# A change to a kernel

A Trainium2 kernel in raw Bass. Each change is traced through the code before it is run; then its result is given, and at the end why.

## The inputs

From the reference program:

~~~python
D_MODEL = 1024
BATCH = 1
SEQ = 128
DEPTH = 4
DEC_BATCH = 1
DEC_SEQ = 256
PAST_LEN = 128
GRID_W = 64
N_MIXERS = 3
N_ATTN_LAYERS = (DEPTH + 2) // 3
N_POOL_LAYERS = (DEPTH + 1) // 3
N_RET_LAYERS = DEPTH // 3
HEAD_DIM = 128
N_HEADS = D_MODEL // HEAD_DIM
N_KV_HEADS = 2
Q_BLOCK = 128
ROPE_THETA = 10000.0
POOL_WINDOWS = (2, 4, 8, 16)
POOL_GROUP = D_MODEL // 4
RET_HEADS = 8
RET_DK = D_MODEL // RET_HEADS
RET_DV = 2 * RET_DK
RET_CHUNK = 128
N_GROUPS = 4
EXPERTS_PER_GROUP = 4
N_EXPERTS = N_GROUPS * EXPERTS_PER_GROUP
D_EXPERT = 256
TOP_K_IN_GROUP = 2
EPS = 1e-6
kernel_name = 'hybrid_diffusion_trunk_step'
~~~

The reference program's inputs, by name, type and shape:

~~~text
x_prompt: float32 [1, 128, 1024]
x_sample: float32 [1, 256, 1024]
cache_k: float32 [1, 2, 128, 2, 128]
cache_v: float32 [1, 2, 128, 2, 128]
state_ret: float32 [1, 1, 2, 8, 128, 256]
c: float32 [1, 1024]
c_ctx: float32 [1024]
norm1: float32 [4, 1024]
norm2: float32 [4, 1024]
w_ada: float32 [4, 1024, 6144]
b_ada: float32 [4, 6144]
attn_w_qkv: float32 [2, 1024, 1536]
attn_q_norm: float32 [2, 128]
attn_k_norm: float32 [2, 128]
attn_w_o: float32 [2, 1024, 1024]
pool_w: float32 [1, 4, 256, 256]
pool_scale: float32 [1, 1024]
ret_w_in: float32 [1, 1024, 6144]
ret_decay_logit: float32 [1, 2, 8]
ret_norm: float32 [1, 2048]
ret_w_out: float32 [1, 2048, 1024]
moe_w_router_g: float32 [4, 1024, 4]
moe_b_router_g: float32 [4, 4]
moe_w_router_e: float32 [4, 1024, 16]
moe_b_router_e: float32 [4, 16]
moe_w_gate: float32 [4, 16, 1024, 256]
moe_w_up: float32 [4, 16, 1024, 256]
moe_w_down: float32 [4, 16, 256, 1024]
norm_f: float32 [1024]
~~~

## The kernel

This version passes the check below. Parts that the changes do not touch are left out, as marked.

~~~python
from contextlib import ExitStack
import numpy as np
D = 1024
KD = D // 128
SEQ, DEC, PAST = 128, 256, 128
TILES = (SEQ + DEC) // 128
T = TILES * 128
COND = (0, 1, 1)
DEPTH = 4
HEADS, KV, HD = 8, 2, 128
NQKV = (HEADS + 2 * KV) * HD
NQK = HEADS + KV
RH, RK, RV = 8, 128, 256
GROUPS, PER = 4, 4
EXPERTS = GROUPS * PER
# ... lines 16 to 21 left out
QUADS = 6
UNITS = 4 * QUADS
STEPS = (T - CAP + SUB - 1) // SUB
EPS = 1e-6
ADA_N = 384
# ... lines 27 to 32 left out
def shape_constants():
    p = np.arange(128, dtype=np.float32)
    ident = np.eye(128, dtype=np.float32)
# ... lines 36 to 52 left out
    scale = np.float32(RK ** -0.5)
# ... lines 54 to 57 left out
    inv = np.float32(10000.0) ** (-np.arange(nf, dtype=np.float32) / np.float32(nf))
# ... lines 59 to 63 left out
    def less_mean(n, win):
        s = np.arange(n)
        lo, hi = np.clip(s - win // 2, 0, n), np.clip(s + win - win // 2, 0, n)
# ... lines 67 to 80 left out
def build_trunk(nc, A, O, depth=DEPTH):
# ... lines 82 to 84 left out
    ALU, ACT, AX = mybir.AluOpType, mybir.ActivationFunctionType, mybir.AxisListType
    ds = bass.ds
    PE, V, S, G = nc.tensor, nc.vector, nc.scalar, nc.gpsimd
    size = lambda shape: 4 * int(np.prod(shape))
    top = [-(-nc.sbuf_base // 64) * 64]
    def place(name, shape, dt=F, at=None):
# ... lines 91 to 98 left out
    panel = [keep(f"panel{i}", [KD, 512]) for i in range(4)]
# ... lines 100 to 102 left out
    dn2_at = dn_at + 2 * size([2, D])
# ... lines 104 to 134 left out
    def region(*items, start=base):
        out, at = [], start
        for name, shape, *dt in items:
            t, at = place(name, shape, *(dt or [F]), at=at)
            out.append(t)
        assert at <= nc.sbuf_usable_end, (at, nc.sbuf_usable_end)
        return out, at
    (xs_in, hT), mix0 = region(("x_scaled_in", [TILES, D]), ("hT", [KD, T]))
    (xs_mid,), _ = region(("x_scaled_mid", [TILES, D]), start=mix0 + size([NQKV]))
    def x_scaled(n, t):
        return xs_in[:, (0, 2, 1)[t], :] if n % 2 == 0 else xs_mid[:, t, :]
    (qkv, kT, ckv, rope), att0 = region(
# ... lines 147 to 153 stand in the diff
    (sqv, ropet), _ = region(("qk_sq", [NQK * HD]), ("rope_t", [NQK * HD]), start=dn2_at)
    (oT, qT), _ = region(("oT", [HEADS, T]), ("qT", [HEADS, T]))
    (pool_m,), _ = region(("pool_table", [4, 2 * SPAN]), start=mix0 + 2 * size([TILES, D]))
    (yTo, rMT), dn_end = region(("yT_odd", [RH, T]), ("ret_mask", [RH, 128]), start=dn2_at)
    assert dn_end <= dn2_at + 2 * size([2, D])
    (rqT, rkT), tmp_end = region(("ret_qT", [T]), ("ret_kT", [T]), start=tmp_at)
    assert tmp_end <= tmp_at + size([2, 512])
    (rqkv, rg, rkd, rqf, rqb, rST, rs0, rs1, rso, rof, kret), _ = region(
# ... lines 162 to 164 left out
        ("ret_o", [TILES, RV]), ("k_ret_sb", [6 * 128 + 2]), start=mix0)
    (rsm,), _ = region(("ret_small", [192]), start=small_at)
    rq, rk, rv = rqkv[:, :, 0:RK], rqkv[:, :, RK:2 * RK], rqkv[:, :, 2 * RK:512]
    (rnorm, rdf, rdb), dn_end = region(("ret_gain", [RH, RV]), ("ret_dec_f", [RH, 128]), ("ret_dec_b", [RH, 128]),
                                       start=dn_at)
    assert dn_end <= dn_at + 2 * size([2, D])
    (yTe,), _ = region(("yT_even", [RH, T]))
# ... lines 172 to 175 left out
    (hlo, hhi), _ = region(("h_lo", [TILES, D], R), ("h_hi", [TILES, D], R), start=mix0)
    (silu, act, actT), small_end = region(("silu", [FE]), ("act", [FE]), ("actT", [2, SLOTS]), start=small_at)
    assert small_end <= small_at + size([3 * FE])
    (gdiff, grow), _ = region(("gate_difference", [D]), ("gate_of_slot", [D]), start=gate_at)
# ... lines 180 to 182 left out
    (ofin,), _ = region(("y_final", [TILES, D]), start=mix0)
# ... lines 184 to 188 left out
    ident, tri, iota = kb[:, 0:128], kb[:, 128:256], kb[:, 256:384]
    sel = kb[:, 384:386]
    tie = kb[:, 386:390]
    at = 390
    caps, at = kb[:, at:at + QUADS - 1], at + QUADS - 1
    hpow, quad, at = kb[:, at:at + 32], kb[:, at + 32:at + 64], at + 64
    steps, at = kb[:, at:at + STEPS], at + STEPS
    lower, at = kb[:, at:at + EXPERTS * EXPERTS].rearrange("p (a b) -> p a b", a=EXPERTS), at + EXPERTS * EXPERTS
    unit_first, at = kb[:, at:at + UNITS], at + UNITS
    slot0, past0, at = kb[:, at:at + EXPERTS], kb[:, at + EXPERTS:at + 2 * EXPERTS], at + 2 * EXPERTS
    in_cap, in_sub = kb[:, at:at + 1], kb[:, at + 1:at + 2]
    biasT = vT[:, 96:288]
    ps = [nc.alloc_psum_tensor(f"bank{i}", [128, 512], F) for i in range(8)]
    sems = {}
    def sem(name):
        if name not in sems:
            sems[name] = nc.alloc_semaphore(name)
        return sems[name]
# ... lines 207 to 210 left out
    WOVEN = STATIC_ADA - 5
    STACKS = ((0, 2), (2, FIRST_ADA), (FIRST_ADA, WIDE_P), (WIDE_P, 2 * WIDE_P), (2 * WIDE_P, WOVEN), (WOVEN, STATIC_ADA))
    woven = ((15, 16), (17, 18), (19,), (20, 21), (22,), (23,), (24,), (25,))
    first_panel = {}
    prj_base = {}
# ... lines 216 to 219 left out
        prj_base[l] = prj
# ... lines 221 to 230 left out
    LATE = [i for i in range(4) if i != first_panel["mix", 1] % 2]
    def released(s):
# ... lines 233 to 236 left out
            return sem("proj_done"), prj_base[l] + TILES * (i + 1)
        if kind == "pool":
            return sem("proj_done"), prj_base[l] + 2 * TILES
# ... lines 240 to 243 left out
        return sem("proj_done"), prj_base[l] + TILES * (i // 2 + 1)
    def panel_landed(eng, s, i=0, per=0):
        eng.wait_ge(sem(f"panel_landed{s % 2}"), 48 * (s // 2 + 1) + i * (48 * per // 2))
    ada_w = A["w_ada"].rearrange("l (k p) n -> l p k n", p=128)
    qkv_w = A["attn_w_qkv"].rearrange("l (k p) n -> l p k n", p=128)
# ... lines 249 to 259 left out
    def squares(n, t, low=False):
        done = TILES * n + TILES * (n // 2)
        if n % 2 == 0:
            return done + t + 1
        if n // 2 % 3 == 1:
            return done + t + 1 + (0 if low else TILES)
        return done + 2 * t + (1 if low else 2)
# ... lines 267 to 280 left out
            self.n, self.base = self.kept + times * self.per, 0
    block = nc.Block()
    ctx = ExitStack()
    ctx.enter_context(block)
    def load_panel(sp, s, src_of, i=0, per=0):
        dst = panel[s % 2]
# ... lines 287 to 292 stand in the diff
            if l < 3:
                return lambda d: [(d[:, KD // 2 * half:KD // 2 * (half + 1), :],
# ... lines 295 to 301 stand in the diff
            pw = A["pool_w"][a].rearrange("g (c p) n -> p (g c) n", p=128)
            return lambda d: [(d[:, :, 0:256], pw)]
        if kind == "rout":
            return lambda d: [(d[:, :, :], rout_w[0, :, (i % 2) * 8:(i % 2) * 8 + 8, (i // 2) * 512:(i // 2) * 512 + 512])]
        raise ValueError(kind)
    def ret_qkv_source(h):
# ... lines 308 to 319 left out
    def load_down(sp, l, e, slot, landed):
        sp.dma_start(dn_ring[slot][:], at_e(dn_w, l, e).rearrange("p (c n) -> p c n", n=D)).then_inc(sem(landed), 16)
# ... lines 322 to 331 left out
    def _(sp):
        def load_ada(idx):
# ... lines 334 to 337 left out
            for (d, a), by in zip(parts, (16, 32)):
                sp.dma_start(d, a).then_inc(sem(f"panel_landed{idx}" if idx < 2 else f"ada_landed{(idx - 2) % 3}"), by)
# ... lines 340 to 346 left out
        def load_gates(l):
            sp.wait_ge(sem("gate_rows_stored"), 16 * (l - 1))
            for into, v, name in ((gate_bc, 0, "mixer_gate_landed"), (moe_gate, 1, "moe_gate_landed")):
                sp.dma_start(into[:], gate_rows[v:v + 1].broadcast_to([128, 2, D])).then_inc(sem(name), 16)
# ... lines 351 to 488 left out
        sp.wait_ge(sem("cache_stored"), 32 * ((depth + 2) // 3))
        atleast(sp, "state_stored", 16 * RH)
    QKV_BANKS = ((0, 2, 4), (5, 6, 3), (0, 1, 2))
    def pe_turn(pe, n, t):
        for half, scaled in enumerate(("xs_dve", "xs_act")):
            pe.wait_ge(sem(scaled), TILES * n + t + 1)
            for k in range(4):
                at = half * 512 + k * 128
                last = PE.transpose(ps[2 * t + half][:, k * 128:(k + 1) * 128], x_scaled(n, t)[:, at:at + 128], ident)
            last.then_inc(sem("hT_ps"), 1)
# ... lines 499 to 501 left out
    def pe_hT(pe, n, t):
        pe.wait_ge(sem("hT_dve"), TILES * n + t + 1)
        pe.wait_ge(sem("hT_act"), TILES * n + t + 1)
# ... lines 505 to 534 left out
    def pe_static_product(pe, idx):
# ... lines 536 to 539 left out
        src = panel[idx] if idx < 2 else ada_ring[(idx - 2) % 3] if idx < WOVEN else panel[LATE[(idx - 2) % 3]]
        i, (lo, hi) = [(i, s) for i, s in enumerate(STACKS) if s[0] <= idx < s[1]][0]
        at = 30 - 2 * (idx - lo)
# ... lines 543 to 554 left out
    def pe_project(pe, s, t, nk, lhs, bank):
        for k in range(nk):
            last = PE.matmul(ps[bank][:], lhs(k, t), panel[s % 2][:, k, :], start=k == 0, stop=k == nk - 1)
        last.then_inc(sem("proj_done"), 1)
    def pe_attention(pe, l):
# ... lines 560 to 565 left out
                    pe.wait_ge(sem("qkT_sb"), done + 1 - len(banks))
# ... lines 567 to 570 left out
                last.then_inc(sem("qkT_ps"), 1)
# ... lines 572 to 586 left out
                project_k(t, KD // 2, KD).then_inc(sem("proj_done"), 1)
# ... lines 588 to 591 left out
                pe.wait_ge(sem("qkv_sb"), 9 * a + 3)
# ... lines 593 to 601 left out
        pe.wait_ge(sem("qkv_sb"), 9 * a + 6)
        if l == 0:
            pe_static_columns(pe, 2)
        pe.wait_ge(sem("cache_landed"), 32 * (a + 1))
        pe.wait_ge(sem("qk_ready"), 3 * TILES * a + 2 * TILES)
# ... lines 607 to 609 left out
            pe.wait_ge(sem("qkv_sb"), 9 * a + 9)
# ... lines 611 to 617 left out
        pe.wait_ge(sem("qk_ready"), 3 * TILES * (a + 1))
        turn(range(HEADS, NQK), (0, 1))
        pe.wait_ge(sem("qkT_sb"), NQK * (a + 1))
        def scores(h):
            b0, g = 2 * (h % 2), h // (HEADS // KV)
            if h >= 2:
                pe.wait_ge(sem("prob"), 3 * (HEADS * a + h - 1))
            PE.matmul(ps[b0][:, 0:128], qT[:, h, 0:128], kT[:, g, 0:128], start=True, stop=True)
            PE.matmul(ps[b0][:, 128:512], qT[:, h, 128:256], kT[:, g, 128:512], start=True, stop=True)
            PE.matmul(ps[b0 + 1][:, 0:384], qT[:, h, 256:384], kT[:, g, 128:512], start=True, stop=True)\
                .then_inc(sem("scores"), 1)
        def turn_probs(h):
            n = HEADS * a + h
            pe.wait_ge(sem("prob_norm"), n + 1)
            if h:
                pe.wait_ge(sem("probT_sb"), 2 * n)
            for c in range(7):
                last = PE.transpose(ps[4 + c // 4][:, (c % 4) * 128:(c % 4) * 128 + 128],
                                    prob[:, h % 2, c * 128:(c + 1) * 128], ident)
                if c in (3, 6):
                    last.then_inc(sem("probT_ps"), 1)
        def outputs(h):
            g = h // (HEADS // KV)
            n = HEADS * a + h
            pe.wait_ge(sem("probT_sb"), 2 * (n + 1))
            if h:
                pe.wait_ge(sem("oT_sb"), n)
            v = lambda t: qkv[:, t, (NQK + g) * HD:(NQK + g + 1) * HD]
            cv = ckv[:, 1, g * HD:(g + 1) * HD]
            b = ps[6]
            PE.matmul(b[:, 0:128], v(0), probT[:, h % 2, 0:128], start=True, stop=True)
            for t in (1, 2):
                for c, vals in enumerate((cv, v(1), v(2))):
                    at = 128 + (t - 1) * 384 + c * 128
                    last = PE.matmul(b[:, t * 128:(t + 1) * 128], vals, probT[:, h % 2, at:at + 128],
                                     start=c == 0, stop=c == 2)
            last.then_inc(sem("oT_ps"), 1)
# ... lines 655 to 659 left out
        for h in range(HEADS):
# ... lines 661 to 670 left out
            outputs(h)
            if l == 0 and h == 6:
                pe_static_product(pe, woven[h][0])
        for i in range(3, 5):
            panel_landed(pe, f + i)
            if i == 3:
                pe.wait_ge(sem("oT_sb"), HEADS * (a + 1))
            for t in range(TILES):
                if (i, t) == (4, 2):
                    pe_turn(pe, 2 * l + 1, 0)
                pe_project(pe, f + i, t, HEADS, lambda k, t: oT[:, k, t * 128:(t + 1) * 128], (0 if i == 3 else 3) + t)
                if l == 0 and 3 * (i - 3) + t < 5:
# ... lines 683 to 688 stand in the diff
        xs = x_scaled(n, t)
        if t == 1:
            pe.wait_ge(sem("moe_added"), TILES * l)
        for half, scaled in enumerate(("xs_dve", "xs_act")):
            pe.wait_ge(sem(scaled), TILES * n + t + 1)
            for k in range(4 * half, 4 * half + 4):
                lhs, g = xs[:, k * 128:(k + 1) * 128], k // 2
                if t == 0:
                    for lo, at in ((0, 0), (64, SPAN + REACH + 64)):
                        last = PE.matmul(ps[half][:, k % 4 * 128 + lo:k % 4 * 128 + lo + 64], lhs, pool_m[:, g, at:at + 64],
# ... lines 699 to 710 left out
    def pe_pool(pe, l):
# ... lines 712 to 719 left out
        for i, bank in enumerate((0, 1, 4)):
            pe_broadcast(bank, 2, i // 2, i % 2).then_inc(sem("gate_ps"), 1)
# ... lines 722 to 744 left out
                last.then_inc(sem("proj_done"), 1)
        pe_static_columns(pe, 5)
        pe_turn(pe, 2 * l + 1, 0)
    def pe_retention(pe, l):
# ... lines 749 to 777 left out
        def mix(h):
# ... lines 779 to 822 left out
        def output(half, part):
            s = f + 2 * RH + 2 * half + part
            panel_landed(pe, s)
            for t in range(TILES):
                if (half, part, t) == (1, 1, 2):
                    pe_turn(pe, 2 * l + 1, 0)
                for k in range(8):
                    src = (yTe, yTo)[k % 2]
# ... lines 831 to 834 left out
                    last.then_inc(sem("proj_done"), 1)
# ... lines 836 to 901 left out
    def pe_gathered_T(half):
        for k in range(4):
            at = half * 512 + k * 128
# ... lines 905 to 1036 left out
    def _(pe):
# ... lines 1038 to 1043 left out
        for t in range(TILES):
            pe_turn(pe, 0, t)
# ... lines 1046 to 1048 left out
        passes = []
        for l in range(depth):
            if l:
                if l > 1:
                    pe_keep_busy(pe, 6)
                if l % 3 != 1:
# ... lines 1055 to 1061 stand in the diff
            for q in range(ROWS):
                pe_row(pe, l, q, passes)
            more_quads(pe, lambda n, p: pe_more(pe, n), passes, l)
            pe.sem_inc(sem("quads_done"), 1)
            pe.wait_ge(sem("unit_PT_sb"), l + 1)
            pe_scatter(pe, lpart, ybuf[:, 0, :], lambda half: pe.wait_ge(sem("row_y"), 2 * ROWS * (l + 1) - 1 + half), "unit_sum")
        for half in range(2):
            for q in range(4):
                last = PE.matmul(ps[6 + half][:, q * 128:(q + 1) * 128],
                                 vT[:, 72 + 4 * half + q:73 + 4 * half + q].broadcast_to([128, 128]), ident,
# ... lines 1072 to 1078 left out
    def _(dve):
        step = Order(dve, "dve_step")
        def finish_mods(l, which, ready, lo=0, hi=KD):
            for v in which:
                out, raw = mods[:, v * KD + lo:v * KD + hi, :], mraw[:, l, v * KD + lo:v * KD + hi, :]
                if v in (1, 4):
                    at = (0 if v == 1 else 32) + l * KD
# ... lines 1086 to 1093 left out
        def collect(i):
            lo, hi = STACKS[i]
# ... lines 1096 to 1098 left out
            raw, bias = mraw[:, l, q, :].rearrange("p (n c) o -> p n c o", c=4), biasT[:, b].rearrange("p (n c) -> p n c", c=4)
            if i < 2:
                raw = mraw[:, 0, 0:16, :].rearrange("p (n b c) o -> p n b c o", b=2, c=4)[:, :, i]
                bias = biasT[:, 0:16].rearrange("p (n b c) -> p n b c", b=2, c=4)[:, :, i]
# ... lines 1103 to 1165 left out
                dve.wait_ge(sem("proj_done"), b + m + 1)
# ... lines 1167 to 1193 left out
        def attention(l):
            a = l // 3
            sums = stat[:, 0:30].rearrange("p (h t) -> p h t", t=TILES)
            means = stat[:, 32:62]
            rs = stat[:, 64:94].rearrange("p (h t) -> p h t", t=TILES)
            dve.wait_ge(sem("attn_landed"), 64 * (a + 1))
            for i, (h0, h1) in enumerate(((0, 4), (4, 8), (8, NQK))):
                o, nh = slice(h0 * HD, h1 * HD), h1 - h0
# ... lines 1202 to 1205 left out
                def squares(t):
                    dve.wait_ge(sem("qkv_sb"), 9 * a + max(3 * i + t + 1, TILES if l == 0 else 0))
                    step(V.tensor_tensor(sqv[:, o], qkv[:, t, o], qkv[:, t, o], ALU.mult))
                    step(V.tensor_reduce(sums[:, h0:h1, t], sqv[:, o].rearrange("p (h d) -> p h d", d=HD), AX.X, ALU.add))
                if whole:
                    for t in range(TILES):
                        squares(t)
                    V.tensor_scalar(stat[:, 32 + 3 * h0:32 + 3 * h1], stat[:, 3 * h0:3 * h1], 1.0 / HD, EPS, ALU.mult, ALU.add)\
                        .then_inc(sem("qk_ms"), 1)
                    dve.wait_ge(sem("qk_rstd"), 5 * a + i + 1)
                for t in range(TILES):
                    if not whole:
                        squares(t)
                        V.tensor_scalar(alone(means)[:, h0:h1, t], sums[:, h0:h1, t], 1.0 / HD, EPS, ALU.mult, ALU.add)\
                            .then_inc(sem("qk_ms"), 1)
                        dve.wait_ge(sem("qk_rstd"), 5 * a + 3 + t)
                    qk3 = qkv[:, t, o].rearrange("p (h d) -> p h d", d=HD)
                    step(V.tensor_tensor(qk3, qk3, rs[:, h0:h1, t:t + 1].broadcast_to([128, nh, HD]), ALU.mult))
                    last = V.tensor_tensor(qk3, qk3, gqk[:, h0 // HEADS, :].unsqueeze(1).broadcast_to([128, nh, HD]), ALU.mult)
                    if t == 0:
                        last.then_inc(sem("qk_ready"), 1)
                        continue
                    step(last)
                    x5 = qkv[:, t, o].rearrange("p (h a b f) -> p h a b f", h=nh, a=2, b=2)
                    r5 = ropet[:, o].rearrange("p (h a b f) -> p h a b f", h=nh, a=2, b=2)
                    tab = rope[:, t - 1, :].rearrange("p (s a b f) -> p s a b f", s=2, a=2, b=2)
# ... lines 1232 to 1237 left out
                    V.tensor_tensor(qkv[:, t, o], qkv[:, t, o], ropet[:, o], ALU.add).then_inc(sem("qk_ready"), 1)
                    dve.wait_ge(sem("qk_ready"), 9 * a + 3 * i + t + 1)
            mx = stat[:, 0:12].rearrange("p (b c) -> p b c", b=4)
            den = stat[:, 12:24].rearrange("p (b c) -> p b c", b=4)
            inv = stat[:, 24:30].rearrange("p (b c) -> p b c", b=2)
            def maxima(h):
                n, b0 = HEADS * a + h, 2 * (h % 2)
                units = (ps[b0][:, 0:128], ps[b0][:, 128:512], ps[b0 + 1][:, 0:384])
                dve.wait_ge(sem("scores"), n + 1)
                for u, src in enumerate(units):
                    last = V.tensor_reduce(mx[:, h % 2, u:u + 1], src, AX.X, ALU.max)
                step(last)
                V.tensor_scalar(mx[:, 2 + h % 2, :], mx[:, h % 2, :], -float(HD) ** -0.5, None, ALU.mult).then_inc(sem("neg_max"), 1)
            def normalise(h):
                dve.wait_ge(sem("prob"), 3 * (HEADS * a + h + 1))
                step(V.reciprocal(inv[:, h % 2, :], den[:, h % 2, :]))
                for u, (lo, hi) in enumerate(((0, 128), (128, 512), (512, 896))):
                    last = V.tensor_scalar(prob[:, h % 2, lo:hi], prob[:, h % 2, lo:hi], inv[:, h % 2, u:u + 1], None, ALU.mult)
                last.then_inc(sem("prob_norm"), 1)
            maxima(0)
            maxima(1)
            normalise(0)
            for h in range(HEADS):
                if h + 1 < HEADS:
# ... lines 1262 to 1267 stand in the diff
            dve.wait_ge(sem("ret_const"), 32)
            z = rsm[:, 0:16]
            neg, e1, w, w2, acc, lg = (rsm[:, 16 * i:16 * i + 16] for i in range(1, 7))
            step(V.tensor_scalar(neg, z, -1.0, None, ALU.mult))
            V.tensor_tensor(neg, z, neg, ALU.min).then_inc(sem("decay_steps"), 1)
            dve.wait_ge(sem("mask_exp"), 1)
            step(V.tensor_scalar(w, e1, 2.0, None, ALU.add))
            step(V.reciprocal(w, w))
# ... lines 1276 to 1289 left out
        def retention(l):
# ... lines 1291 to 1296 left out
            def panel_terms(h, lo, hi):
                for i in range(lo, hi):
                    j, k, o = i // 16, i % 16 // 2, i % 2
                    src, out = panel[2 + j][:, k, 0:ADA_N], ada_sum[:, o, j * ADA_N:(j + 1) * ADA_N]
# ... lines 1301 to 1397 left out
                dve.wait_ge(sem("cache_stored"), 32 * (l // 3 + 1))
# ... lines 1399 to 1429 left out
        def units(l):
# ... lines 1431 to 1548 left out
        def place(j, table, u, units_n, signal, from_n=0):
# ... lines 1550 to 1702 left out
        passes = []
        for l in range(depth):
            if l == 0:
                collect(0)
                finish_mods(0, (0, 1), 1, 0, KD // 2)
                for t in range(TILES):
# ... lines 1709 to 1717 stand in the diff
                collect(4)
            route(l)
            place(0, rt[:, 192:240].rearrange("p (t e) -> p t e", t=TILES), 0, 2, "row_P", 1)
            low_part(l, 0, 2)
            for t in range(TILES):
                low_part(l, 1, t)
# ... lines 1724 to 1755 left out
    def _(act_e):
# ... lines 1757 to 1783 left out
        def evacuate(l, sub, t, lo=4, hi=KD):
# ... lines 1785 to 1788 left out
            for k in range(lo, hi):
                last = S.activation(hT_out(k, t), ps[2 * t + 1][:, (k - 4) * 128:(k - 3) * 128], ACT.Identity,
                                    bias=mod_col(3 * sub, k, c), scale=mod_col(1 + 3 * sub, k, c))
            if hi == KD:
                last.then_inc(sem("hT_act"), 1)
        def norm(l, sub):
# ... lines 1795 to 1801 left out
            for what, t in order.split():
# ... lines 1803 to 1820 left out
                elif what == "v":
                    e.wait_ge(sem("hT_ps"), 2 * TILES * n + 3 + t)
                    for k in range(2 * t, 2 * t + 2):
                        last = S.activation(hT[:, k, SEQ:T], ps[POOL_BANKS[t]][:, k % 2 * DEC:k % 2 * DEC + DEC], ACT.Copy,
                                            scale=mod_col(1, k, 1))
# ... lines 1826 to 1847 left out
        def attention(l):
            a = l // 3
            e.dma_start(ckv[:, 0, :], A["cache_k"][0, a].rearrange("s h d -> s (h d)")).then_inc(sem("cache_landed"), 16)
            e.dma_start(ckv[:, 1, :], A["cache_v"][0, a].rearrange("s h d -> s (h d)")).then_inc(sem("cache_landed"), 16)
            e.dma_start(gqk[:, 0, :], A["attn_q_norm"][a:a + 1, :].broadcast_to([128, HD])).then_inc(sem("attn_landed"), 16)
            e.dma_start(gqk[:, 1, :], A["attn_k_norm"][a:a + 1, :].broadcast_to([128, HD])).then_inc(sem("attn_landed"), 16)
            e.dma_start(rope[:], A["k_rope"]).then_inc(sem("attn_landed"), 32)
            def panel_rows(i):
                for t in range(TILES):
                    e.wait_ge(sem("proj_done"), prj_base[l] + 3 * i + t + 1)
                    S.activation(qkv[:, t, i * 512:(i + 1) * 512], ps[QKV_BANKS[i][t]][:], ACT.Copy).then_inc(sem("qkv_sb"), 1)
                    if l == 0 and (i, t) == (2, 1):
                        stack_copy(2)
# ... lines 1861 to 1866 left out
            for h in range(NQK):
# ... lines 1868 to 1871 left out
                e.wait_ge(sem("qkT_ps"), NQK * a + h + 1)
                if h < HEADS:
                    S.activation(qT[:, h, :], b[:, 0:T], ACT.Copy).then_inc(sem("qkT_sb"), 1)
                else:
                    S.activation(kT[:, h - HEADS, 0:128], b[:, 0:128], ACT.Copy)
                    S.activation(kT[:, h - HEADS, 128:256], b[:, 384:512], ACT.Copy)
                    S.activation(kT[:, h - HEADS, 256:512], b[:, 128:384], ACT.Copy).then_inc(sem("qkT_sb"), 1)
            e.dma_start(O["new_cache_k"][0, a].rearrange("s h d -> s (h d)"), qkv[:, 0, HEADS * HD:NQK * HD])\
                .then_inc(sem("cache_stored"), 16)
            e.dma_start(O["new_cache_v"][0, a].rearrange("s h d -> s (h d)"), qkv[:, 0, NQK * HD:])\
                .then_inc(sem("cache_stored"), 16)
            def soft(h):
                n, b0 = HEADS * a + h, 2 * (h % 2)
                units = ((ps[b0][:, 0:128], 0, 128), (ps[b0][:, 128:512], 128, 512), (ps[b0 + 1][:, 0:384], 512, 896))
                e.wait_ge(sem("neg_max"), n + 1)
                if h >= 2:
                    e.wait_ge(sem("probT_ps"), 2 * (n - 1))
                for u, (src, lo, hi) in enumerate(units):
                    S.activation(prob[:, h % 2, lo:hi], src, ACT.Exp, bias=stat[:, 6 + 3 * (h % 2) + u:7 + 3 * (h % 2) + u],
                                 scale=float(HD) ** -0.5, accum_out=stat[:, 12 + 3 * (h % 2) + u:13 + 3 * (h % 2) + u])\
                        .then_inc(sem("prob"), 1)
            def probs_T(h):
                n = HEADS * a + h
                if h >= 2:
                    e.wait_ge(sem("oT_ps"), n - 1)
                e.wait_ge(sem("probT_ps"), 2 * n + 1)
                S.activation(probT[:, h % 2, 0:512], ps[4][:], ACT.Copy).then_inc(sem("probT_sb"), 1)
                e.wait_ge(sem("probT_ps"), 2 * n + 2)
                S.activation(probT[:, h % 2, 512:896], ps[5][:, 0:384], ACT.Copy).then_inc(sem("probT_sb"), 1)
            soft(0)
            soft(1)
            probs_T(0)
            for h in range(HEADS):
                if h + 2 < HEADS:
                    soft(h + 2)
                if h + 1 < HEADS:
                    probs_T(h + 1)
                e.wait_ge(sem("oT_ps"), HEADS * a + h + 1)
# ... lines 1910 to 1915 stand in the diff
            S.activation(rsm[:, 32:48], rsm[:, 16:32], ACT.Exp).then_inc(sem("mask_exp"), 1)
            e.wait_ge(sem("decay_steps"), 2)
            lgc = lambda d, h: rsm[:, 96 + 8 * d + h:97 + 8 * d + h]
            for h in range(RH):
                if h >= 2:
                    e.wait_ge(sem("mask_done"), h - 1)
                S.activation(rMT[:, h, :], kret[:, 0:128], ACT.Exp, scale=lgc(0, h)).then_inc(sem("mask_exp"), 1)
                S.activation(rof[:, h % 2, 0:128], kret[:, 256:384], ACT.Exp, scale=lgc(1, h)).then_inc(sem("mask_exp"), 1)
                S.activation(rdf[:, h, :], kret[:, 512:640], ACT.Exp, scale=lgc(0, h))
                S.activation(rdb[:, h, :], kret[:, 640:768], ACT.Exp, scale=lgc(1, h))
            S.activation(rsm[:, 112:120], rsm[:, 96:104], ACT.Exp, scale=kret[:, 768:769])
            S.activation(rsm[:, 120:128], rsm[:, 104:112], ACT.Exp, scale=kret[:, 769:770])
            S.activation(rsm[:, 128:144], rsm[:, 96:112], ACT.Exp, scale=128.0).then_inc(sem("mask_exp"), 1)
            st_in, st_out = A["state_ret"], O["new_state_ret"]
            e.wait_ge(sem("mask_done"), RH)
            with e.Fori(0, RH) as h:
# ... lines 1932 to 1934 left out
                for t in (0, 2):
                    S.activation(rqkv[:, t, :], ps[t][:], ACT.Copy).then_inc(sem("ret_in_sb"), 1)
# ... lines 1937 to 1939 left out
                S.activation(rkT[:], ps[6][:, 0:T], ACT.Copy).then_inc(sem("ret_T_sb"), 1)
                e.wait_ge(sem("ret_U_ps"), h + 1)
                atleast(e, "state_stored", 16 * h)
                S.activation(rso[:], ps[5][:].rearrange("p (a v) -> p a v", a=2), ACT.Copy).then_inc(sem("ret_state_out"), 1)
# ... lines 1944 to 1952 left out
        def route(l):
            if l % 3 == 2:
                atleast(e, "state_stored", 16 * RH)
            for m in range(2 * TILES):
                t, half = divmod(m, 2)
                e.wait_ge(sem("h_tokens"), 2 * TILES * l + m + 1)
                S.activation(hhi[:, t, half * 512:half * 512 + 512], ps[m][:], ACT.Copy).then_inc(sem("h_hi"), 1)
            S.preload_act_table(ACT.Exp)
        def gate_shares(l):
            e.wait_ge(sem("route_exp_in"), l + 1)
            S.activation(rt[:, 385:400], rt[:, 370:385], ACT.Exp).then_inc(sem("route_exp"), 1)
# ... lines 1964 to 1976 left out
        def row(l, q, passes):
# ... lines 1978 to 1984 left out
            else:
# ... lines 1986 to 1988 left out
                S.activation(lpart[:], ps[4][:, 0:T], ACT.Copy).then_inc(sem("unit_PT_sb"), 1)
# ... lines 1990 to 1994 left out
            S.activation(actT[:], ps[3][:, 0:256].rearrange("p (c s) -> p c s", c=2), ACT.Copy).then_inc(sem("row_actT_sb"), 1)
# ... lines 1996 to 2004 left out
        def more(n, p):
            atleast(e, "o_gather", 2 * n + 2)
            S.activation(hgt[:, 0:512], ps[0][:], ACT.Copy)
            S.activation(hgt[:, 512:1024], ps[1][:], ACT.Copy).then_inc(sem("o_copied"), 1)
            atleast(e, "o_hT", n + 1)
            S.activation(hg[:, 1, 0:4, :], ps[0][:].rearrange("p (k s) -> p k s", k=4), ACT.Copy)
            S.activation(hg[:, 1, 4:8, :], ps[1][:].rearrange("p (k s) -> p k s", k=4), ACT.Copy).then_inc(sem("o_copied"), 1)
# ... lines 2012 to 2014 left out
            S.activation(actT[:], ps[3][:, 0:256].rearrange("p (c s) -> p c s", c=2), ACT.Copy).then_inc(sem("o_copied"), 1)
            atleast(e, "o_PT", n + 1)
            S.activation(hgt[:, 0:T], ps[4][:, 0:T], ACT.Copy).then_inc(sem("o_copied"), 1)
# ... lines 2018 to 2025 left out
        stack_copy(0)
        stack_copy(1)
        e.dma_start(router[:], A["router"]).then_inc(sem("router_landed"), 16)
        passes = []
        for l in range(depth):
            if l % 3 == 2:
# ... lines 2032 to 2040 stand in the diff
            norm(l, 1)
            route(l)
# ... lines 2043 to 2048 stand in the diff
            if 1 <= l < depth - 1:
                e.wait_ge(sem("gate_rows_stored"), 16 * l)
        for t in range(TILES):
            square(2 * depth, t)
    @block.gpsimd
    def _(pool):
        for name, c in CREDIT.items():
            pool.sem_inc(sem(name), c)
        def inverse_root(n, t):
            pool.wait_ge(sem("msq"), TILES * n + t + 1)
            G.tensor_tensor(rstd[:, t:t + 1], msq[:, t:t + 1], hpow[:, 0:1], ALU.pow).then_inc(sem("rstd"), 1)
        def combine(l):
# ... lines 2061 to 2063 left out
            for i in range(2 * TILES):
# ... lines 2065 to 2067 left out
                elif i == 5:
                    pool.wait_ge(sem("row_gateup"), ROWS * (l + 1))
                G.indirect_dma_start(ytok[i], None, y_rows[:],
                                     bass.IndirectOffsetOnAxis(slot_of_token[:, a, t:t + 1], 0))\
                    .then_inc(sem(f"y_gathered{i}"), 16)
        G.memset(tmp[:], 0.0).then_inc(sem("cleared"), 1)
        pool.wait_ge(sem("const_landed"), 16)
        for l in range(depth):
# ... lines 2076 to 2082 stand in the diff
                                    hpow[:, 0:3 * (h1 - h0)], ALU.pow).then_inc(sem("qk_rstd"), 1)
                of_keys = lambda at, t: stat[:, at:at + 30].rearrange("p (h t) -> p h t", t=TILES)[:, HEADS:NQK, t]
                for t in range(TILES):
                    pool.wait_ge(sem("qk_ms"), 5 * a + 3 + t)
                    G.tensor_tensor(of_keys(64, t), of_keys(32, t), hpow[:, 0:KV], ALU.pow).then_inc(sem("qk_rstd"), 1)
            elif l % 3 == 2:
                with pool.Fori(0, RH) as h:
                    pool.wait_ge(sem("ret_var"), h + 1)
                    G.tensor_tensor(rsm[:, 176:179], rsm[:, 172:175], hpow[:, 0:3], ALU.pow).then_inc(sem("ret_rstd"), 1)
            for m in range(2 * TILES - 1):
# ... lines 2093 to 2095 left out
                G.tensor_tensor(x[:, t, o], x[:, t, o], tmp[:, m % 2, :], ALU.add).then_inc(sem("mix_added"), 1)
# ... lines 2097 to 2108 left out
def kernel(**inputs):
# ... lines 2110 to 2117 left out
    for n, at, wide in (("g", 0, GROUPS), ("e", GROUPS, EXPERTS)):
        weights[..., at:at + wide] = np.asarray(inputs["moe_w_router_" + n]).reshape(DEPTH, KD, 128, wide).transpose(2, 0, 1, 3)
    bias = np.concatenate([np.asarray(inputs["moe_b_router_" + n]) for n in ("g", "e")], axis=1).reshape(1, -1)
# ... lines 2121 to 2124 left out
    feeds, A, O = {}, {}, {}
    for n, a in arrays.items():
        feeds["in_" + n] = a
        A[n] = nc.dram_tensor("in_" + n, a.shape, mybir.dt.from_np(a.dtype), kind="ExternalInput").ap()
    for n, shape in _OUTS.items():
        O[n] = nc.dram_tensor("out_" + n, shape, mybir.dt.float32, kind="ExternalOutput").ap()
# ... lines 2131 to 2133 left out
~~~

## The check

Each version is built for the chip and then run in the instruction-level simulator with its race detector on. The run must end, and the outputs must be finite and agree with the reference within bounds. A version can fail by a data race, a semaphore race, a deadlock, NaN or inf, wrong values, a read of memory that it has not written, or a refusal by the build. The simulator fills memory that was never written with NaN and refuses most reads of bytes that still belong to an earlier tile.

## Change 1, to the kernel above

~~~diff
--- before.py
+++ after.py
@@ -147,7 +147,8 @@
         ("qkv", [TILES, NQKV]), ("kT", [KV, 512]), ("cache_rows", [2, KV * HD]), ("rope_tab", [2, 256]),
         start=mix0)
     (gqk, stat), _ = region(("qk_gain", [2, HD]), ("attn_stat", [96]), start=small_at)
-    (prob, probT), dn_end = region(("prob", [2, 896]), ("probT", [2, 896]), start=dn2_at)
+    (rope_late, gqk_late), _ = region(("rope_tab_late", [2, 256]), ("qk_gain_late", [2, HD]), start=mix0 + 2 * size([TILES, D]))
+    (prob, probT, ropet_late), dn_end = region(("prob", [2, 896]), ("probT", [2, 896]), ("rope_t_late", [4 * HD]), start=dn2_at)
     assert dn_end <= dn2_at + 2 * size([2, D])
     (first_qkv,), dn_end = region(("first_qkv_panel", [KD, 512]), start=dn2_at)
     assert dn_end <= dn2_at + 2 * size([2, D])
@@ -287,6 +288,9 @@
         parts = src_of(dst)
         for n, (d, a) in enumerate(parts):
             sp.dma_start(d, a).then_inc(sem(f"panel_landed{s % 2}"), 48 - 16 * (len(parts) - 1) if n == 0 else 16)
+    LATE_PARTS = (0, 2, 1)
+    LATE_HEADS = ((0, 4), (8, NQK), (4, 8))
+    LATE_BANKS = ((0, 2, 4), (5, 6, 3), (7, 3, 7))
     def panel_source(kind, l, i):
         a = l // 3
         if kind == "ada":
@@ -295,7 +299,8 @@
                                    A["ada_panels"][l, i, half].rearrange("p (k n) -> p k n", n=WIDE)) for half in range(2)]
             return lambda d: [(d[:, :, 0:ADA_N], ada_w[l, :, :, ds(i * ADA_N, ADA_N)])]
         if kind == "attn" and not isinstance(i, int) or kind == "attn" and i < 3:
-            return lambda d: [(d[:, :, :], qkv_w[a, :, :, i * 512:(i + 1) * 512])]
+            part = LATE_PARTS[i] if l else i
+            return lambda d: [(d[:, :, :], qkv_w[a, :, :, part * 512:(part + 1) * 512])]
         if kind == "attn":
             return lambda d: [(d[:, :, :], wo_w[a, :, :, (i - 3) * 512:(i - 2) * 512])]
         if kind == "pool":
@@ -683,6 +688,116 @@
                     pe_static_product(pe, 26 + 3 * (i - 3) + t)
         if l == 0:
             pe_static_columns(pe, 4)
+    late_qT = lambda h: oT[:, 4 + h, :] if h < 4 else qT[:, h, :]
+    def pe_late_attention(pe, l):
+        f, a = first_panel["mix", l], l // 3
+        turned = NQK * a
+        spots = {h: turned + i + 1 for i, h in enumerate((0, 1, 2, 3, 8, 9, 4, 5, 6, 7))}
+        def turn_head(h, bank):
+            b = ps[bank]
+            for t in range(TILES):
+                last = PE.transpose(b[:, t * 128:(t + 1) * 128], qkv[:, t, h * HD:(h + 1) * HD], ident)
+            if h >= HEADS:
+                last = PE.transpose(b[:, 384:512], ckv[:, 0, (h - HEADS) * HD:(h - HEADS + 1) * HD], ident)
+            last.then_inc(sem("qkT_ps"), 1)
+        def project(i, t, lo=0, hi=KD):
+            for k in range(lo, hi):
+                last = PE.matmul(ps[LATE_BANKS[i][t]][:], hT[:, k, t * 128:(t + 1) * 128], panel[(f + i) % 2][:, k, :],
+                                 start=k == 0, stop=k == KD - 1)
+            if hi == KD:
+                last.then_inc(sem("proj_done"), 1)
+        def scores(h):
+            b0, g = 2 * (h % 2), h // (HEADS // KV)
+            if h >= 2:
+                pe.wait_ge(sem("prob"), 3 * (HEADS * a + h - 1))
+            if h >= 4:
+                pe.wait_ge(sem("qkT_sb"), spots[h])
+            PE.matmul(ps[b0][:, 0:128], late_qT(h)[:, 0:128], kT[:, g, 0:128], start=True, stop=True)
+            PE.matmul(ps[b0][:, 128:512], late_qT(h)[:, 128:256], kT[:, g, 128:512], start=True, stop=True)
+            PE.matmul(ps[b0 + 1][:, 0:384], late_qT(h)[:, 256:384], kT[:, g, 128:512], start=True, stop=True)\
+                .then_inc(sem("scores"), 1)
+        def turn_probs(h):
+            n = HEADS * a + h
+            pe.wait_ge(sem("prob_norm"), n + 1)
+            if h:
+                pe.wait_ge(sem("probT_sb"), 2 * n)
+            for c in range(7):
+                last = PE.transpose(ps[4 + c // 4][:, (c % 4) * 128:(c % 4) * 128 + 128],
+                                    prob[:, h % 2, c * 128:(c + 1) * 128], ident)
+                if c in (3, 6):
+                    last.then_inc(sem("probT_ps"), 1)
+        def outputs(h):
+            g = h // (HEADS // KV)
+            n = HEADS * a + h
+            pe.wait_ge(sem("probT_sb"), 2 * (n + 1))
+            if h:
+                pe.wait_ge(sem("oT_sb"), n)
+            v = lambda t: qkv[:, t, (NQK + g) * HD:(NQK + g + 1) * HD]
+            cv = ckv[:, 1, g * HD:(g + 1) * HD]
+            b = ps[6]
+            PE.matmul(b[:, 0:128], v(0), probT[:, h % 2, 0:128], start=True, stop=True)
+            for t in (1, 2):
+                for c, vals in enumerate((cv, v(1), v(2))):
+                    at = 128 + (t - 1) * 384 + c * 128
+                    last = PE.matmul(b[:, t * 128:(t + 1) * 128], vals, probT[:, h % 2, at:at + 128],
+                                     start=c == 0, stop=c == 2)
+            last.then_inc(sem("oT_ps"), 1)
+        panel_landed(pe, f)
+        pe_hT(pe, 2 * l, 0)
+        project(0, 0)
+        for t in (1, 2):
+            pe_turn(pe, 2 * l, t)
+        for t in (1, 2):
+            pe_hT(pe, 2 * l, t)
+            project(0, t)
+        panel_landed(pe, f + 1)
+        for t in range(TILES):
+            project(1, t)
+        panel_landed(pe, f + 2)
+        project(2, 0)
+        pe.wait_ge(sem("qkv_sb"), 9 * a + 6)
+        project(2, 1)
+        pe.wait_ge(sem("cache_landed"), 32 * (a + 1))
+        pe.wait_ge(sem("qk_ready"), 9 * a + 3)
+        for h in range(3):
+            turn_head(h, 4 + h)
+        pe.wait_ge(sem("qkT_sb"), spots[0])
+        turn_head(3, 4)
+        pe.wait_ge(sem("qk_ready"), 9 * a + 6)
+        for h in range(HEADS, NQK):
+            turn_head(h, h % 2)
+        pe.wait_ge(sem("qkv_sb"), 9 * a + 7)
+        project(2, 2, 0, KD // 2)
+        pe.wait_ge(sem("qkv_sb"), 9 * a + 8)
+        pe.wait_ge(sem("qkT_sb"), spots[NQK - 1])
+        scores(0)
+        scores(1)
+        project(2, 2, KD // 2, KD)
+        turn_probs(0)
+        for h in range(HEADS):
+            if h + 2 < HEADS:
+                scores(h + 2)
+            if h + 2 == HEADS:
+                outputs(h)
+            if h + 1 < HEADS:
+                turn_probs(h + 1)
+            if h == 1:
+                pe.wait_ge(sem("qkv_sb"), 9 * a + 9)
+                pe.wait_ge(sem("qk_ready"), 9 * a + 9)
+            if 1 <= h <= 4:
+                if h > 1:
+                    pe.wait_ge(sem("qkT_sb"), spots[h + 2])
+                turn_head(h + 3, 7)
+            if h + 2 != HEADS:
+                outputs(h)
+        for i in range(3, 5):
+            panel_landed(pe, f + i)
+            if i == 3:
+                pe.wait_ge(sem("oT_sb"), HEADS * (a + 1))
+            for t in range(TILES):
+                if (i, t) == (4, 2):
+                    pe_turn(pe, 2 * l + 1, 0)
+                pe_project(pe, f + i, t, HEADS, lambda k, t: oT[:, k, t * 128:(t + 1) * 128], (0 if i == 3 else 3) + t)
     POOL_BANKS = (2, 3, 6, 5)
     def pe_pool_turn(pe, l, t):
         n = 2 * l
@@ -1055,7 +1170,7 @@
                     pe_turn(pe, 2 * l, 0)
                 if l > 1:
                     pe_keep_busy(pe, 2)
-            (pe_attention, pe_pool, pe_retention)[l % 3](pe, l)
+            (pe_attention, pe_pool, pe_retention, pe_late_attention)[l](pe, l)
             pe_route(pe, l)
             pe_first_gather(pe, l)
             pe_row_T(pe, l, 0)
@@ -1262,6 +1377,84 @@
                     normalise(h + 1)
                 if l == 0 and h == 6:
                     collect(3)
+                if h + 2 < HEADS:
+                    maxima(h + 2)
+        def late_attention(l):
+            a = l // 3
+            means = stat[:, 32:62].rearrange("p (h t) -> p h t", t=TILES)
+            rs = stat[:, 64:94].rearrange("p (h t) -> p h t", t=TILES)
+            dve.wait_ge(sem("attn_landed"), 64 * (a + 1))
+            def squares(i, t):
+                (h0, h1), n = LATE_HEADS[i], 3 * i + t + 1
+                nh = h1 - h0
+                sq = ropet_late[:, 0:nh * HD]
+                dve.wait_ge(sem("qkv_sb"), 9 * a + n)
+                step(V.tensor_tensor(sq, qkv[:, t, h0 * HD:h1 * HD], qkv[:, t, h0 * HD:h1 * HD], ALU.mult))
+                step(V.tensor_reduce(means[:, h0:h1, t], sq.rearrange("p (h d) -> p h d", d=HD), AX.X, ALU.add))
+                V.tensor_scalar(means[:, h0:h1, t], means[:, h0:h1, t], 1.0 / HD, EPS, ALU.mult, ALU.add)\
+                    .then_inc(sem("qk_ms"), 1)
+            def scale(i, t):
+                (h0, h1), n = LATE_HEADS[i], 3 * i + t + 1
+                nh = h1 - h0
+                qk3 = qkv[:, t, h0 * HD:h1 * HD].rearrange("p (h d) -> p h d", d=HD)
+                dve.wait_ge(sem("qk_rstd"), 5 * a + n)
+                step(V.tensor_tensor(qk3, qk3, rs[:, h0:h1, t:t + 1].broadcast_to([128, nh, HD]), ALU.mult))
+                last = V.tensor_tensor(qk3, qk3, gqk_late[:, h0 // HEADS, :].unsqueeze(1).broadcast_to([128, nh, HD]), ALU.mult)
+                if t == 0:
+                    last.then_inc(sem("qk_ready"), 1)
+                    return
+                step(last)
+                x5 = qkv[:, t, h0 * HD:h1 * HD].rearrange("p (h a b f) -> p h a b f", h=nh, a=2, b=2)
+                r5 = ropet_late[:, 0:nh * HD].rearrange("p (h a b f) -> p h a b f", h=nh, a=2, b=2)
+                tab = rope_late[:, t - 1, :].rearrange("p (s a b f) -> p s a b f", s=2, a=2, b=2)
+                for b in range(2):
+                    for hh in range(2):
+                        last = V.tensor_tensor(r5[:, :, hh, b, :], x5[:, :, hh, 1 - b, :],
+                                               tab[:, 1, hh, b, :].unsqueeze(1).broadcast_to([128, nh, 32]), ALU.mult)
+                step(last)
+            def rotate(i, t):
+                (h0, h1), n = LATE_HEADS[i], 3 * i + t + 1
+                o, nh = slice(h0 * HD, h1 * HD), h1 - h0
+                qk3 = qkv[:, t, o].rearrange("p (h d) -> p h d", d=HD)
+                step(V.tensor_tensor(qk3, qk3, rope_late[:, t - 1, 0:128].unsqueeze(1).broadcast_to([128, nh, HD]), ALU.mult))
+                V.tensor_tensor(qkv[:, t, o], qkv[:, t, o], ropet_late[:, 0:nh * HD], ALU.add).then_inc(sem("qk_ready"), 1)
+                dve.wait_ge(sem("qk_ready"), 9 * a + n)
+            mx = stat[:, 0:12].rearrange("p (b c) -> p b c", b=4)
+            den = stat[:, 12:24].rearrange("p (b c) -> p b c", b=4)
+            inv = stat[:, 24:30].rearrange("p (b c) -> p b c", b=2)
+            def maxima(h):
+                n, b0 = HEADS * a + h, 2 * (h % 2)
+                units = (ps[b0][:, 0:128], ps[b0][:, 128:512], ps[b0 + 1][:, 0:384])
+                dve.wait_ge(sem("scores"), n + 1)
+                for u, src in enumerate(units):
+                    last = V.tensor_reduce(mx[:, h % 2, u:u + 1], src, AX.X, ALU.max)
+                step(last)
+                V.tensor_scalar(mx[:, 2 + h % 2, :], mx[:, h % 2, :], -float(HD) ** -0.5, None, ALU.mult).then_inc(sem("neg_max"), 1)
+            def normalise(h):
+                dve.wait_ge(sem("prob"), 3 * (HEADS * a + h + 1))
+                step(V.reciprocal(inv[:, h % 2, :], den[:, h % 2, :]))
+                for u, (lo, hi) in enumerate(((0, 128), (128, 512), (512, 896))):
+                    last = V.tensor_scalar(prob[:, h % 2, lo:hi], prob[:, h % 2, lo:hi], inv[:, h % 2, u:u + 1], None, ALU.mult)
+                last.then_inc(sem("prob_norm"), 1)
+            for i in range(3):
+                for t in range(TILES if i < 2 else 2):
+                    squares(i, t)
+                    scale(i, t)
+                    if t:
+                        rotate(i, t)
+            maxima(0)
+            maxima(1)
+            normalise(0)
+            normalise(1)
+            squares(2, 2)
+            maxima(2)
+            scale(2, 2)
+            normalise(2)
+            maxima(3)
+            rotate(2, 2)
+            for h in range(2, HEADS):
+                if h + 1 < HEADS:
+                    normalise(h + 1)
                 if h + 2 < HEADS:
                     maxima(h + 2)
         def decay_tables():
@@ -1709,9 +1902,11 @@
                     evacuate(0, 0, t)
                 collect(1)
                 finish_mods(0, (0, 1), 2, KD // 2, KD)
-            if l % 3 == 0:
+            if l == 0:
                 attention(l)
-            elif l % 3 == 2:
+            elif l == 3:
+                late_attention(l)
+            elif l == 2:
                 retention(l)
             residual(l)
             if l == 0:
@@ -1910,6 +2105,77 @@
                 S.activation(oT[:, h, :], ps[6][:, 0:T], ACT.Copy).then_inc(sem("oT_sb"), 1)
                 if l == 0 and h == 5:
                     stack_copy(3)
+        def late_tables():
+            a = (depth - 1) // 3
+            e.dma_start(gqk_late[:, 0, :], A["attn_q_norm"][a:a + 1, :].broadcast_to([128, HD])).then_inc(sem("attn_landed"), 16)
+            e.dma_start(gqk_late[:, 1, :], A["attn_k_norm"][a:a + 1, :].broadcast_to([128, HD])).then_inc(sem("attn_landed"), 16)
+            e.dma_start(rope_late[:], A["k_rope"]).then_inc(sem("attn_landed"), 32)
+        def late_attention(l):
+            a = l // 3
+            e.dma_start(ckv[:, 0, :], A["cache_k"][0, a].rearrange("s h d -> s (h d)")).then_inc(sem("cache_landed"), 16)
+            e.dma_start(ckv[:, 1, :], A["cache_v"][0, a].rearrange("s h d -> s (h d)")).then_inc(sem("cache_landed"), 16)
+            def panel_rows(i, t):
+                o = LATE_PARTS[i] * 512
+                e.wait_ge(sem("proj_done"), prj_base[l] + 3 * i + t + 1)
+                S.activation(qkv[:, t, o:o + 512], ps[LATE_BANKS[i][t]][:], ACT.Copy).then_inc(sem("qkv_sb"), 1)
+            def queries(h, place, bank):
+                e.wait_ge(sem("qkT_ps"), NQK * a + place)
+                S.activation(late_qT(h), ps[bank][:, 0:T], ACT.Copy).then_inc(sem("qkT_sb"), 1)
+            def keys(g, place):
+                b = ps[g]
+                e.wait_ge(sem("qkT_ps"), NQK * a + place)
+                S.activation(kT[:, g, 0:128], b[:, 0:128], ACT.Copy)
+                S.activation(kT[:, g, 128:256], b[:, 384:512], ACT.Copy)
+                S.activation(kT[:, g, 256:512], b[:, 128:384], ACT.Copy).then_inc(sem("qkT_sb"), 1)
+            def soft(h):
+                n, b0 = HEADS * a + h, 2 * (h % 2)
+                units = ((ps[b0][:, 0:128], 0, 128), (ps[b0][:, 128:512], 128, 512), (ps[b0 + 1][:, 0:384], 512, 896))
+                e.wait_ge(sem("neg_max"), n + 1)
+                if h >= 2:
+                    e.wait_ge(sem("probT_ps"), 2 * (n - 1))
+                for u, (src, lo, hi) in enumerate(units):
+                    S.activation(prob[:, h % 2, lo:hi], src, ACT.Exp, bias=stat[:, 6 + 3 * (h % 2) + u:7 + 3 * (h % 2) + u],
+                                 scale=float(HD) ** -0.5, accum_out=stat[:, 12 + 3 * (h % 2) + u:13 + 3 * (h % 2) + u])\
+                        .then_inc(sem("prob"), 1)
+            def probs_T(h):
+                n = HEADS * a + h
+                if h >= 2:
+                    e.wait_ge(sem("oT_ps"), n - 1)
+                e.wait_ge(sem("probT_ps"), 2 * n + 1)
+                S.activation(probT[:, h % 2, 0:512], ps[4][:], ACT.Copy).then_inc(sem("probT_sb"), 1)
+                e.wait_ge(sem("probT_ps"), 2 * n + 2)
+                S.activation(probT[:, h % 2, 512:896], ps[5][:, 0:384], ACT.Copy).then_inc(sem("probT_sb"), 1)
+            def output_T(h):
+                e.wait_ge(sem("oT_ps"), HEADS * a + h + 1)
+                S.activation(oT[:, h, :], ps[6][:, 0:T], ACT.Copy).then_inc(sem("oT_sb"), 1)
+            for i in range(2):
+                for t in range(TILES):
+                    panel_rows(i, t)
+            panel_rows(2, 0)
+            panel_rows(2, 1)
+            for h in range(4):
+                queries(h, h + 1, 4 + h % 3)
+            for g in range(KV):
+                keys(g, 5 + g)
+            e.dma_start(O["new_cache_k"][0, a].rearrange("s h d -> s (h d)"), qkv[:, 0, HEADS * HD:NQK * HD])\
+                .then_inc(sem("cache_stored"), 16)
+            e.dma_start(O["new_cache_v"][0, a].rearrange("s h d -> s (h d)"), qkv[:, 0, NQK * HD:])\
+                .then_inc(sem("cache_stored"), 16)
+            soft(0)
+            soft(1)
+            panel_rows(2, 2)
+            probs_T(0)
+            for h in range(HEADS):
+                if h + 2 < HEADS:
+                    soft(h + 2)
+                if h + 2 == HEADS:
+                    output_T(h)
+                if h + 1 < HEADS:
+                    probs_T(h + 1)
+                if 1 <= h <= 4:
+                    queries(h + 3, h + 6, 7)
+                if h + 2 != HEADS:
+                    output_T(h)
         def retention(l):
             e.dma_start(rnorm[:].rearrange("p h v -> p (h v)"), A["ret_norm"].broadcast_to([128, RH * RV])).then_inc(sem("table_landed"), 16)
             e.wait_ge(sem("decay_steps"), 1)
@@ -2032,9 +2298,11 @@
                 e.dma_start(kret[:], A["k_ret"]).then_inc(sem("ret_const"), 16)
                 e.dma_start(rsm[:, 0:16], A["ret_decay_logit"].rearrange("l a h -> l (a h)").broadcast_to([128, 16])).then_inc(sem("ret_const"), 16)
             norm(l, 0)
-            if l % 3 == 0:
+            if l == 0:
                 attention(l)
-            elif l % 3 == 2:
+            elif l == 3:
+                late_attention(l)
+            elif l == 2:
                 retention(l)
             if l == 0:
                 e.dma_start(pool_m[:], A["k_pool"]).then_inc(sem("table_landed"), 16)
@@ -2043,6 +2311,8 @@
             row_gathered(l, 0)
             row_turned(l, 0)
             gate_shares(l)
+            if l == 2:
+                late_tables()
             for q in range(ROWS):
                 row(l, q, passes)
             more_quads(e, more, passes, l)
@@ -2076,7 +2346,14 @@
             a = l // 3
             for t in range(TILES):
                 inverse_root(2 * l, t)
-            if l % 3 == 0:
+            if l == 3:
+                by_tile = lambda at, h0, h1, t: stat[:, at:at + 30].rearrange("p (h t) -> p h t", t=TILES)[:, h0:h1, t]
+                for i, (h0, h1) in enumerate(LATE_HEADS):
+                    for t in range(TILES):
+                        pool.wait_ge(sem("qk_ms"), 5 * a + 3 * i + t + 1)
+                        G.tensor_tensor(by_tile(64, h0, h1, t), by_tile(32, h0, h1, t), hpow[:, 0:h1 - h0], ALU.pow)\
+                            .then_inc(sem("qk_rstd"), 1)
+            elif l % 3 == 0:
                 for i, (h0, h1) in enumerate(((0, 4), (4, 8))):
                     pool.wait_ge(sem("qk_ms"), 5 * a + i + 1)
                     G.tensor_tensor(stat[:, 64 + 3 * h0:64 + 3 * h1], stat[:, 32 + 3 * h0:32 + 3 * h1],
~~~

### Trace

1. Hunks in order.
- Regions: `rope_late`, `gqk_late` at mix0+24576; `ropet_late` appended after `prob`, `probT` at `dn2_at`.
- `LATE_PARTS`, `LATE_HEADS`, `LATE_BANKS`; `panel_source` swaps panels 1 and 2 when `l` is nonzero.
- `late_qT` and `pe_late_attention`: banks 0-7; proj_done, qkT_ps, scores, probT_ps, oT_ps.
- PE dispatch is indexed by `[l]`.
- DVE `late_attention`: stat, ropet_late, qkv; qk_ms, qk_ready, neg_max, prob_norm.
- DVE dispatch.
- ACT `late_tables` and `late_attention`: qkv_sb, qkT_sb, prob, probT_sb, oT_sb, attn_landed.
- ACT dispatch, with `late_tables()` in layer 2 after `gate_shares`.
- Pool: nine per-tile root steps at l=3 on qk_ms and qk_rstd.

2. Space. `prob` is 2*896*4 = 7168 bytes, `probT` 7168 and `rope_t_late` 2048, together 16384. The limit is `2 * size([2, D])` = 16384, so the `<=` assert holds with equality. The late tables end at mix0+24576+2048+1024 = mix0+27648. The attention region puts qkv at 18432 bytes, kT at 4096 and the cache at 2048, so `rope` starts at mix0+24576, exactly where `rope_late` starts. `gqk_late` lies after it and overlaps nothing of layer 3's attention.

3. Does layer 2's MoE use mix0+24576..27648 after `late_tables` writes there? `hlo` and `hhi` end at mix0+24576. `pool_m` starts at that same address, is loaded in layer 0 before `norm(l, 1)`, and must survive layer 0's MoE until layer 1. Its index `SPAN + REACH + 64` plus 64 must fit in `2 * SPAN`, so SPAN is at least 128 and the table at least 4096 bytes. It covers the new 3072 bytes. The scratch lines are left out, but this lifetime supports the choice.

4. Are layer 2's retention users finished by then? ACT first passes `atleast(e, "state_stored", 16 * RH)` in `route`, then `route_exp_in` at l+1, which follows DVE's routing of the post-retention tokens. The state-out DMAs are covered by the first wait, the retention arithmetic by the second. `attn_landed` gets 64 in layer 0 and 64 more here; DVE waits for 128, the whole total, so partial DMA increments cannot satisfy it early.

5. Panel order. Panels are columns 0-511, 1024-1535, 512-1023: heads 0-3, then heads 8, 9 with V, then heads 4-7. `LATE_HEADS` and `o = LATE_PARTS[i] * 512` agree. Counts with a=1: qkv_sb 10..18, qk_ready 10..18, qk_ms 6..14 (layer 0 gave 2+3 = 5). Pool's `5*a+3*i+t+1` matches both ends. `hpow[:, 0:h1-h0]` has width 4, 2, 4, equal to the strided operands.

6. Projection banks. The turns use 2t and 2t+1. `project(0,0)` takes bank 0 after `pe_hT(...,0)`; banks 2 and 4 follow their own evacuations; 5, 6, 3 follow. Bank 7 takes `project(2,0)`; its earlier readers are partly unseen, but this comes after hT of all three tiles of layer 3. `project(2,1)` reuses bank 3 after qkv_sb 15, the copy of (1,2). `project(2,2)` reuses bank 7 after qkv_sb 16. Its group is split around scores in banks 0-3; nothing else writes bank 7 between, so its written bits survive, as the Trainium skill's PSUM page states for bits cleared per bank.

7. Head-turn banks. Heads 0, 1, 2 go to 4, 5, 6 after qkv_sb 15; head 3 to bank 4 after `spots[0]`; keys to banks 0, 1. ACT reads `4 + h % 3` = 4, 5, 6, 4, in agreement. `spots` gives heads 0-3 11-14, keys 15-16, heads 4-7 17-20, the ACT order. `scores(0)` and `scores(1)` wait for 16 and for qkv_sb 17, so banks 0-3 are drained. Heads 4-7 share bank 7: the first waits for qkv_sb 18, the others for `spots[h + 2]`, the preceding head's copy.

8. Does a query overwrite live data? `oT` lies over `xs_in`, and `qT` over `hT`, both 12288 bytes. Heads 0-3 go into `oT[:, 4..7]`, over xs already transposed. Heads 4-7 go into hT rows 4-7; head 4's copy waits on a transpose issued after the final `project(2, 2, KD // 2, KD)`, and matmuls complete in program order by the TensorE page. `output_T(4)` overwrites query 0 long after scores 0; `output_T(7)` overwrites query 3 after scores 3. Closed.

9. Could the delayed tile deadlock? PE issues scores 0, 1, the rest of (2,2), then `turn_probs(0)`. ACT does soft 0, 1 and then `panel_rows(2, 2)`. DVE's normalise 0 and 1 are met, then `squares(2, 2)` waits for qkv_sb 18, already enabled. `maxima(2)` needs scores 2, which PE reaches after prob_norm 9. Normalise 2 needs soft 2, whose neg_max precedes it. `maxima(3)` needs scores 3, issued at h=1 before PE waits on qk_ready 18; rotate follows on DVE. So PE's wait closes.

10. Middle and last trips. At h=2 PE's scores 4 waits for 17, supplied by ACT at h=1. `turn_head(5)` precedes `outputs(2)`, and ACT copies query 5 before output 2. At h=6 both sides put output 6 before the probability turn of 7; `outputs(6)` needs probT of head 6, copied in trip 5. At h=7 only output 7 remains. No cycle appears.

11. DVE scratch. `means` at 32-61 and `rs` at 64-93 miss the softmax slots 0-29, so interleaving maxima with tile (2,2) is harmless. `ropet_late` holds the squares until the stepped reduce, then the rotated products; normalise 2 and maxima 3 do not touch it before `rotate(2, 2)`. The VectorE page warns that same-engine reads need a semaphore; `step` or a qk_ready wait stands at each dependence.

12. The ring at dn2. Both 8192-byte slots already contain `prob` or `probT` bytes, so a safe down load there must follow the probabilities' use. The last `ropet_late` read precedes head 4's turn and hence the later outputs. Earlier, `sqv` and `ropet` spanned 10240 bytes, both slots, at about the same phase. The SP waits themselves are left out.

13. Cache stores read heads 8, 9 and V after qk_ready 15 and `keys`; later DVE work alters only heads 4-7. V and cached V are landed before `outputs(0)`. Softmax buffers alternate with probT_ps and oT_ps waits. The output projection waits for all oT and finds banks 0-5 drained.

14. Forecast: no fault follows from the printed lines. The riskiest access is the early DMA into the late tables; `route_exp_in` orders it after retention, and `pool_m`'s lifetime supports the free space. Unseen MoE scratch and SP waits leave some doubt.

Verdict before the run: it passes the check (chance of passing: 80 in 100).

### Result

The version passed the check. It also gave the right result on a Trainium2 chip.

## Why change 1 passed

A near version read memory that it had not written, or went out of bounds:

~~~text
RuntimeError: Attempt to read data for sbuf tensor hT_88 (id: 45) accessed memory that's potentially conflicting with
  - qT_105 (line 94, 
~~~

From that version to this one:

~~~diff
--- before.py
+++ after.py
@@ -689,4 +689,5 @@
         if l == 0:
             pe_static_columns(pe, 4)
+    late_qT = lambda h: oT[:, 4 + h, :] if h < 4 else qT[:, h, :]
     def pe_late_attention(pe, l):
         f, a = first_panel["mix", l], l // 3
@@ -712,7 +713,7 @@
             if h >= 4:
                 pe.wait_ge(sem("qkT_sb"), spots[h])
-            PE.matmul(ps[b0][:, 0:128], qT[:, h, 0:128], kT[:, g, 0:128], start=True, stop=True)
-            PE.matmul(ps[b0][:, 128:512], qT[:, h, 128:256], kT[:, g, 128:512], start=True, stop=True)
-            PE.matmul(ps[b0 + 1][:, 0:384], qT[:, h, 256:384], kT[:, g, 128:512], start=True, stop=True)\
+            PE.matmul(ps[b0][:, 0:128], late_qT(h)[:, 0:128], kT[:, g, 0:128], start=True, stop=True)
+            PE.matmul(ps[b0][:, 128:512], late_qT(h)[:, 128:256], kT[:, g, 128:512], start=True, stop=True)
+            PE.matmul(ps[b0 + 1][:, 0:384], late_qT(h)[:, 256:384], kT[:, g, 128:512], start=True, stop=True)\
                 .then_inc(sem("scores"), 1)
         def turn_probs(h):
@@ -2120,5 +2121,5 @@
             def queries(h, place, bank):
                 e.wait_ge(sem("qkT_ps"), NQK * a + place)
-                S.activation(qT[:, h, :], ps[bank][:, 0:T], ACT.Copy).then_inc(sem("qkT_sb"), 1)
+                S.activation(late_qT(h), ps[bank][:, 0:T], ACT.Copy).then_inc(sem("qkT_sb"), 1)
             def keys(g, place):
                 b = ps[g]
~~~

The easiest place to break was the early query copy. `qT` lies over `hT`: each is `[8, 384]` floats, 12288 bytes, second in its region after another 12288 bytes. PE turns heads 0 to 3 before `project(2, 2, 0, KD // 2)`, which still reads tile 2 of `hT` rows 0 to 3. Its `pe.wait_ge(sem("qkT_sb"), spots[0])` even forces query 0 to be copied before that read.

`late_qT` keeps this right: heads 0 to 3 go to `oT[:, 4 + h, :]`, over `xs_in`, whose three tiles were already transposed. Heads 4 to 7 enter `qT` rows 4 to 7 only after a `turn_head` issued behind the last half of `project(2, 2)`. Query 3's last read, scores 3, precedes even `output_T(4)`.

The near version copied every head into `qT[:, h, :]`. Its message says a read of `hT` met bytes belonging to `qT`; the reading instruction is not named, likely the `project(2, 2)` matmuls. The deciding rule, that a buffer may not be reused while an earlier value is still to be read, follows from the code's layout and order, and the message confirms it.

The trace in hindsight. The forecast was right. Step 8 decided it: heads 0 to 3 over transposed `xs_in`, head 4's copy behind the last `project(2, 2, KD // 2, KD)`. Recounted: `spots` run 11 to 20, qkv_sb 10 to 18, the dn2 region totals 16384 bytes. Step 14 ranked the early table DMA above the query placement, where the near version failed. Steps 3 and 12 leaned on left-out scratch and SP lines; in this run those doubts produced no fault.

To carry over. When part of a projection is postponed past the head turns, check that no early query copy lands in a buffer aliased with the projection's still unread input, and that its substitute place is dead until its last read.
